# Transformer trunk: local and dilated attention, gated linear attention, two SwiGLU feed-forwards

A Trainium2 kernel in Tile, and a series of changes to it. Each change is traced through the code, then its result is given.

The kernel keeps the residual as eight 128-row blocks over 512 tokens and runs an attention phase, a SwiGLU phase, a gated linear attention phase and a second SwiGLU phase. The operands of `mm3`, `chunk_of` and `product` are split into a high and a low float32r part, and `mm3` and `chunk_of` sum three products of these parts in one PSUM bank. ScalarE makes the high parts and the activations, VectorE the low parts and elementwise sums, both evacuate PSUM, and DMA queues stream weights into rotating slots of tags such as "wf", from which the split parts go to "wh" and "wl". Tile generates the semaphores from the accesses to each tile, grants slots at first writes, and takes `high_priority` as a hint and the edges of `issue_after` as part of the order. In `down`, each output block sums 22 hidden tiles in a "pp" bank and adds the block that was kept in DRAM.

## The inputs

The reference program's inputs, by name, type and shape:

~~~text
x: float32 [1, 512, 1024]
attn_norm: float32 [2, 1024]
ffn_norm: float32 [2, 1024]
a_w_in: float32 [1, 1024, 9216]
a_q_norm: float32 [1, 3, 64]
a_k_norm: float32 [1, 3, 64]
a_w_out: float32 [1, 1024, 1024]
b_w_in: float32 [1, 1024, 3104]
b_w_gate_f: float32 [1, 16, 512]
b_gate_bias_f: float32 [1, 512]
b_w_gate_b: float32 [1, 16, 512]
b_gate_bias_b: float32 [1, 512]
b_out_norm: float32 [1, 4, 256]
b_w_out: float32 [1, 1024, 1024]
ffn_w_gate_up: float32 [2, 1024, 5632]
ffn_w_down: float32 [2, 2816, 1024]
~~~

## The kernel

This version passes the check below. Parts that the changes do not touch are left out, as marked.

~~~python
import math
from contextlib import ExitStack, contextmanager, nullcontext
from functools import partial
from itertools import chain
import numpy as np
import concourse.bacc as _bacc
import concourse.bass as bass
import concourse.tile as tile
from concourse import mybir
from concourse.bass_utils import run_bass_kernel_spmd
from concourse.masks import make_identity
F32 = mybir.dt.float32
F32R = mybir.dt.float32r
AF = mybir.ActivationFunctionType
ALU = mybir.AluOpType
AX = mybir.AxisListType
PSUM = bass.MemoryType.PSUM
DRAM = bass.MemoryType.DRAM
P = 128
D = 1024
S = 512
KT = D // P
NT = S // P
HEADS = 16
HD = 64
HID = 2816
NH = HID // P
EPS = 1e-6
BIG = 1e30
B_HEADS = 4
DV = 256
TAU = 16.0
AHEAD = 100
OUT = 300
class Trunk:
    def __init__(self, ctx, tc, ins):
        self.tc = tc
        self.nc = tc.nc
        self.ins = ins
        base = ctx.enter_context(tc.tile_pool(name="base", bufs=1))
        self.pools = {tag: (base, n) for tag, n in self.BASE.items()}
        self.ps = ctx.enter_context(tc.tile_pool(name="ps", bufs=1, space=PSUM))
        self.dr = ctx.enter_context(tc.tile_pool(name="dr", bufs=1, space=DRAM))
        self.n = 0
        self.visiting({})
    BASE = {"xs": 16, "h": 8, "wf": 2, "wh": 3, "wl": 3, "R": 1, "acc": 1, "sq": 1,
            "cols": 1, "ident": 1, "ones": 1, "eps": 1}
    ATTN = {"zq": 3, "qk": 8, "v": 8, "zs": 2, "wb": 2, "sm": 3, "pt": 4, "ob": 2, "on": 2, "ao": 4,
            "tab": 2, "masks": 1, "ms": 1, "Rc": 1, "ebias": 1, "mst": 1,
            "qv": 2, "qr": 2, "qtmp": 2, "st": 2, "t2": 2, "stn": 2, "st0": 2, "mw": 2, "mL": 5}
    FFN = {"Rc": 4, "wB": 2, "a": NH - KT}
    MIX = {"wA": 4, "sh": 4, "sl": 4, "g": 7}
    GLA = {"qk": 8, "r": 8, "v": 8, "wg": 1, "z": 1, "rs": 2, "A": 2, "qs": 6, "kT": 6, "e": 4, "y": 1, "c": 1, "wa": 4,
           "state": 6, "later": 1, "reset": 1, "Rc": 1, "mid": 2, "full": 4}
    PBUFS = {"pp": 4, "s": 2, "t": 1, "o": 1}
    @contextmanager
    def phase(self, name, bufs):
        outer = self.pools
        with self.tc.tile_pool(name=name, bufs=1, reuse_waits="tile") as pool:
            self.pools = {**outer, **{tag: (pool, n) for tag, n in bufs.items()}}
            yield
        self.pools = outer
    def t(self, tag, shape=(P, S), dt=F32):
        self.n += 1
        pool, bufs = self.pools[tag]
        return pool.tile(list(shape), dt, tag=tag, name=f"{tag}_{self.n}", bufs=bufs)
    def p(self, tag, shape=(P, S)):
        self.n += 1
        return self.ps.tile(list(shape), F32, tag=tag, name=f"p{tag}_{self.n}",
                            bufs=self.PBUFS[tag])
    def consts(self):
        nc, t = self.nc, self.t
        self.cols = t("cols", (P, 48))
        nc.sync.dma_start(self.cols, self.ins["cols"])
        self.ident = t("ident", (P, P))
        make_identity(nc, self.ident)
        nc.scalar.preload_act_table_set("natural_log_exp_and_others")
        self.eps = t("eps", (P, 1))
        nc.vector.memset(self.eps, EPS)
        self.ones = t("ones", (P, P), F32R)
        nc.vector.memset(self.ones.bitcast(F32), 1.0)
    def split(self, src, shape, tag_h, tag_l):
        nc = self.nc
        hi = self.t(tag_h, shape, F32R)
        lo = self.t(tag_l, shape, F32R)
        nc.scalar.activation(hi, src, AF.Copy)
        self.low = nc.vector.tensor_sub(lo, src, hi.bitcast(F32))
        return hi, lo
    def weight(self, dram, cols, tag=None):
        with self.tc.high_priority(offset=AHEAD):
            wf = self.t("wf", (P, cols))
            self.loaded = self.nc.sync.dma_start(wf, dram)
            return self.split(wf, (P, cols), tag or "wh", tag or "wl")
    def mm3(self, out, w, xs, start, stop):
        mm = self.nc.tensor.matmul
        for k, ((wh, wl), x) in enumerate(zip(w, xs)):
            for n, part in enumerate(x):
                mm(out, lhsT=wh, rhs=part, start=start and k + n == 0, stop=False)
        for k, ((wh, wl), x) in enumerate(zip(w, xs)):
            self.multiplied = mm(out, lhsT=wl, rhs=x[0], start=False, stop=stop and k == len(w) - 1)
    def rsqrt_small(self, out, v, tmp):
        nc = self.nc
        nc.scalar.activation(out, v, AF.Ln)
        nc.scalar.activation(out, out, AF.Exp, scale=-0.5)
        nc.vector.tensor_mul(tmp, out, out)
        nc.vector.tensor_mul(tmp, tmp, v)
        nc.vector.tensor_scalar(tmp, tmp, -0.5, 1.5, op0=ALU.mult, op1=ALU.add)
        nc.vector.tensor_mul(out, out, tmp)
    def rsqrt_wide(self, ss, count, tag):
# ... lines 110 to 113 left out
        v = self.t("e")
        nc.vector.tensor_scalar(v, ss, 1.0 / count, EPS, op0=ALU.mult, op1=ALU.add)
        y2 = self.t("e")
        nc.scalar.activation(y2, r, AF.Square)
        nc.vector.scalar_tensor_tensor(v, v, -0.5, y2, op0=ALU.mult, op1=ALU.mult)
        nc.vector.scalar_tensor_tensor(r, v, 1.5, r, op0=ALU.add, op1=ALU.mult)
        return r
    def gained(self, src, col, width=S):
        nc = self.nc
        xh = self.t("xs", (P, width), F32R)
        xl = self.t("xs", (P, width), F32R)
        nc.scalar.activation(xh, src, AF.Copy, scale=col)
        nc.vector.scalar_tensor_tensor(xl, src, col, xh.bitcast(F32),
                                       op0=ALU.mult, op1=ALU.subtract)
        return xh, xl
    def enter_norm(self, m, src, col):
        nc = self.nc
        self.x[m] = self.gained(src, col)
        self.add_square(m, src)
    def add_square(self, m, src, tag="sq"):
        nc = self.nc
        if m == 0:
            self.acc = self.t("acc")
            nc.scalar.activation(self.acc, src, AF.Square)
        else:
            sq = self.t(tag)
            nc.scalar.activation(sq, src, AF.Square)
            nc.vector.tensor_add(self.acc, self.acc, sq)
    def column_sums(self, ps, hi, lo):
        self.nc.tensor.matmul(ps, lhsT=self.ones, rhs=hi, start=True, stop=False)
        self.nc.tensor.matmul(ps, lhsT=self.ones, rhs=lo, start=False, stop=True)
    def finish_norm(self):
        ss = self.p("s")
        self.column_sums(ss, *self.split(self.acc, (P, S), "e", "e"))
        return self.rsqrt_wide(ss, D, "R")
# ... lines 149 to 169 left out
    def sum_parts(self, m, i, n=1):
        f, hi, lo = self.sums[m]
        self.on_act = self.nc.scalar.activation(hi[:, i:i + n], f[:, i:i + n], AF.Copy)
        self.on_dve = self.nc.vector.tensor_sub(lo[:, i:i + n], f[:, i:i + n], hi[:, i:i + n].bitcast(F32))
# ... lines 174 to 184 left out
    def last_sums(self):
        nc = self.nc
        for m in range(KT // 2):
            f = self.sums[m][0]
            nc.vector.tensor_sub(f[:, 2], f[:, 2], f[:, 3])
            nc.vector.scalar_tensor_tensor(f[:, 3], self.h[m + 4][:, 0:256], self.minus[:, m:m + 1], f[:, 1],
                                           op0=ALU.mult, op1=ALU.subtract)
            self.sum_parts(m, 2, 2)
    def token_norm(self):
# ... lines 194 to 202 left out
        return r
    def swiglu(self, layer, col_next, out_projection):
        with self.phase(f"ffn{layer}", self.FFN), self.phase(f"mix{layer}", self.MIX):
            acts = []
            self.col0 = 16 + 8 * layer
            self.x = [None] * KT
            self.sums = [None] * (KT // 2)
            if layer:
                with self.tc.issue_after(self.gated.ins):
                    self.nc.scalar.preload_act_table_set("natural_log_exp_and_others")
            out_projection()
            self.gate_up(layer, acts)
            self.down(layer, acts, col_next)
    def forms(self, dram, own, ahead=0):
# ... lines 217 to 219 left out
        started = ahead
        def load(block, tag, at=None, queue=nc.sync):
            raw[tag] = []
            for i in range(n):
                w = self.t(at or tag, (P, 1024))
                queue.dma_start(w, dram[block, i])
                raw[tag].append(w)
        def add(tag, block):
            for i in range(n):
                self.added = nc.gpsimd.dma_start(raw[tag][i], dram[block, i], accum_op=ALU.add)
        def ready(tag):
            return [self.split(w, (P, 1024), "wh", "wl") for w in raw[tag]]
        def sums(queue=nc.sync):
            load(0, "wA", queue=queue)
            add("wA", 2)
            load(3, "wB", queue=queue)
            raw["wC"] = raw["wB"]
            if not started:
                other_sum()
        def other_sum(queue=nc.sync):
            load(3, "wB", "wA", queue=queue)
            add("wB", 2)
        def first():
            if own and ahead:
                with self.tc.high_priority(offset=OUT):
                    sums(nc.gpsimd)
            if not own:
                load(0, "wA")
                return ready("wA")
            load(0, "wf")
            with nullcontext() if ahead else self.tc.issue_after(self.copied.ins):
                return ready("wf")
        def second():
            if own and not started:
                with self.tc.issue_after(self.added.ins):
                    sums()
            load(1, "wf")
            return ready("wf")
        def fifth():
            if not own:
                add("wA", 2)
                load(3, "wB")
                raw["wC"] = raw["wB"]
            elif started:
                other_sum(nc.gpsimd)
            return ready("wA")
        def sixth():
            if not own:
                load(2, "wf")
            for i in range(n):
                nc.vector.tensor_add(raw["wA"][i], raw["wA"][i], raw["wC"][i])
            return ready("wA")
        def third():
            add("wA", 1)
            return ready("wC")
        def seventh():
            if own:
                return ready("wB")
            for i in range(n):
                nc.vector.tensor_add(raw["wf"][i], raw["wf"][i], raw["wC"][i])
            return ready("wf")
        def fourth():
            return ready("wA")
        for step in (first, second, fifth, sixth, third, seventh, fourth):
            with self.tc.high_priority(offset=AHEAD + ahead):
                w = step()
            ahead = 0
            yield w
    def product(self, acc, x, w, width, start, apart=False):
        mm = self.nc.tensor.matmul
        per = 1024 // width
        last = KT // 2 - 1
        def high(i, k, wh):
            f = slice(k % per * width, (k % per + 1) * width)
            for x_part, first in zip(x[k], (start and k == 0, False)):
                mm(acc[i][:, 0:width], lhsT=x_part[:, i * P:(i + 1) * P], rhs=wh[:, f], start=first, stop=False,
                   skip_group_check=True)
        def low(i, k, wl):
            f = slice(k % per * width, (k % per + 1) * width)
            self.multiplied = mm(acc[i][:, 0:width], lhsT=x[k][0][:, i * P:(i + 1) * P], rhs=wl[:, f], start=False,
                                 stop=k == last, skip_group_check=True)
        for n, (wh, wl) in enumerate(w):
            ks = range(n * per, n * per + per)
            for group in ((0,), (1,)) if apart or n == len(w) - 1 else ((0, 1),):
                for i in group:
                    for k in ks:
                        high(i, k, wh)
                for i in group:
                    for k in ks:
                        low(i, k, wl)
    def gate_up(self, layer, acts):
        nc = self.nc
        ACT, DVE = nc.scalar.activation, nc.vector
# ... lines 313 to 318 left out
        self.kept = self.dr.tile([KT, P, S], F32, name=f"h_dram_{layer}")
# ... lines 320 to 322 left out
        turned = self.dr.tile([NH, 4, 32, 4, P], F32, name=f"turned_{layer}")
        def turn(half, done, ys):
            for n, y in enumerate(ys):
                f = slice(n * 256, (n + 1) * 256)
                DVE.transpose(y.rearrange("p b g j -> p g b j")[:, 2 * half:2 * half + 2],
                              done[:, :, f].rearrange("p i (b j) -> p i b j", j=32))
        def put(j, ys, queue):
            for n, y in enumerate(ys):
                c = 4 * j + 2 * n
                to = turned[c:c + 2].rearrange("c b i a e -> a i (c b) e")
                for r in range(4):
                    queue.dma_start(to[r], y[32 * r:32 * r + 32].rearrange("i b g j -> i b (g j)"))
        def get():
            c = len(acts)
            if c < min(4 * (j - 1), NH):
                a = self.t("h") if c < KT else late[c - KT]
                nc.sync.dma_start(a, turned[c].rearrange("b i a e -> (b i) (a e)"))
                acts.append(a)
        ys = None
        for j in range(6):
# ... lines 343 to 345 left out
            keep = lambda: self.t("g", (P, 2, S))
            def copy(src):
                out = keep()
                for i in range(2):
                    self.copied = ACT(out[:, i, 0:width], src[i][:, 0:width], AF.Copy)
                return out
# ... lines 352 to 358 left out
            def gates():
                for i in range(2):
                    e = g1[:, i, 0:width]
                    DVE.tensor_add(e, b2[i][:, 0:width], e)
                    ACT(e, e, AF.Silu, scale=R[:, i:i + 1])
# ... lines 364 to 382 left out
            def summed(i):
                DVE.tensor_add(h1[:, i, 0:width], b3[i][:, 0:width], h1[:, i, 0:width])
            def gated(i):
                e = h1[:, i, 0:width]
                DVE.scalar_tensor_tensor(e, e, R[:, 4 + i:5 + i], g1[:, i, 0:width], op0=ALU.mult, op1=ALU.mult)
# ... lines 388 to 393 left out
            if j == 0:
                with self.tc.issue_after(self.multiplied.ins):
                    R = self.token_norm()
# ... lines 397 to 426 left out
            turn(1, h2, ys)
        with self.tc.high_priority(offset=AHEAD), self.tc.issue_after(before.ins):
            early += [self.halves(acts[k], k) for k in range(2, 8)]
        j = 6
        for c in range(4 * j - 4 - len(acts)):
            get()
        put(5, ys, nc.sync)
        j = 7
        for c in range(NH - len(acts)):
            get()
        with self.tc.issue_after(silu.ins):
            nc.scalar.preload_act_table_set("natural_log_exp_and_others")
    def halves(self, a, k):
        nc = self.nc
        tag = "g" if k > 15 else "sl" if k > 11 else "sh" if k > 7 else "wB" if k > 5 else "wA"
        both = self.t(tag, (P, 1024), F32R)
        hi, lo = both[:, 0:S], both[:, S:]
        nc.scalar.activation(hi, a, AF.Copy)
        nc.vector.tensor_sub(lo, a, hi.bitcast(F32))
        return hi, lo
    def down_part(self, ps, layer, m, k, end, pairs):
        for k0, kn in ((0, 8), (8, 8), (16, 6)):
            if k0 <= k < min(end, k0 + kn):
                if k == k0:
                    self.down_w = self.weight(self.ins["down"][layer, m, :, k0 * P:(k0 + kn) * P], kn * P)
                wh, wl = self.down_w
                top = min(end, k0 + kn)
                w = [[part[:, (n - k0) * P:(n - k0 + 1) * P] for part in (wh, wl)] for n in range(k, top)]
                step = 1 if k or top > 2 else 2
                for n in range(0, top - k, step):
                    self.mm3(ps, w[n:n + step], pairs[k + n:k + n + step], k + n == 0, k + n + step == NH)
                k = top
        return ps, pairs
    def down(self, layer, acts, col_next):
        nc = self.nc
        ps, pairs = self.started
        for k in range(len(pairs), NH):
            pairs.append(self.halves(acts[k], k))
        self.x = [None] * KT
        banks = [ps, self.p("pp")]
        for end in (16, NH):
            for m in range(2):
                self.down_part(banks[m], layer, m, 16 if end == NH else 2 - 2 * m, end, pairs)
        for m in range(KT):
            if m < 2:
                ps = banks[m]
            else:
                ps = self.p("pp")
                self.down_part(ps, layer, m, 0, NH, pairs)
            h = self.t("h")
            nc.sync.dma_start(h, self.kept[m])
            self.h[m] = h
            order = "p (g a j) -> p a g j"
            nc.vector.tensor_add(h.rearrange(order, a=4, j=32), ps.rearrange("p (a g j) -> p a g j", a=4, j=32),
                                 h.rearrange(order, a=4, j=32))
            if col_next is not None:
                self.enter_norm(m, self.h[m], self.cols[:, col_next + m:col_next + m + 1])
    def attn_consts(self):
        nc, t = self.nc, self.t
        self.masks = t("masks", (P, 544))
        nc.sync.dma_start(self.masks, self.ins["masks"])
        rope = [t("on", (P, 2, 4, HD)) for _ in range(2)]
        for o in range(2):
            nc.sync.dma_start(rope[o], self.ins["rope"][o])
        gains = [t("ob", (P, 2, 3, HD)) for _ in range(2)]
        for i in range(2):
            nc.sync.dma_start(gains[i], self.ins["qk_gain"][i].partition_broadcast(P))
        self.tab = {}
        kinds = {"k": (0, (1, 1), (1, 2)), "q": (0, (0, 1), (0, 2)), "qk": (1, (0, 0), (1, 0))}
        for kind, (order, *parts) in kinds.items():
            tabs = []
            for i in range(2):
                tab = t("tab" if kind == "qk" else "qk", (P, 4, 2, HD))
                for half, (qk, g) in enumerate(parts):
                    gb = gains[i][:, qk, g, :].unsqueeze(1).to_broadcast([P, 4, HD])
                    nc.vector.scalar_tensor_tensor(
                        tab[:, :, half], gb, -0.125 if qk == 0 else 1.0, rope[order][:, i],
                        op0=ALU.mult, op1=ALU.mult)
                tabs.append(tab)
            self.tab[kind] = tabs
        ms = t("ms", (P, 12))
        half = t("mst", (P, 2, NT))
        for p in range(NT):
            for i in range(2):
                xt = t("v")
                nc.sync.dma_start(xt, self.ins["x_tok"][:, p, i * S:(i + 1) * S])
                nc.scalar.activation(xt, xt, AF.Square, accum_out=half[:, i, p:p + 1])
        nc.vector.tensor_add(ms[:, 0:4], half[:, 0], half[:, 1])
        msd = self.dr.tile([S], F32, name="ms_dram")
        for r in range(4):
            nc.sync.dma_start(msd.rearrange("(s r p) -> r s p", r=4, p=4)[r], ms[32 * r:32 * r + 32, 0:4])
        nc.sync.dma_start(ms[:, 4:8], msd.rearrange("(j i) -> i j", i=P))
        nc.sync.dma_start(ms[0:64, 8:9], msd[448:512].unsqueeze(1))
        nc.sync.dma_start(ms[64:128, 8:9], msd[0:64].unsqueeze(1))
        nc.sync.dma_start(ms[:, 9:12], msd[64:448].rearrange("(j i) -> i j", i=P))
        self.Rc = t("Rc", (P, 12))
        self.ebias = t("ebias", (P, 12))
        tmp = t("mst", (P, 12))
        for c in (slice(0, 4), slice(4, 12)):
            nc.vector.tensor_scalar(ms[:, c], ms[:, c], 1.0 / D, EPS, op0=ALU.mult, op1=ALU.add)
            nc.vector.tensor_scalar(self.ebias[:, c], ms[:, c], EPS, None, op0=ALU.mult)
            self.rsqrt_small(self.Rc[:, c], ms[:, c], tmp[:, c])
    def linear(self, dram):
        wh, wl = self.weight(dram, KT * P)
        ps = self.p("pp")
        for k in range(KT):
            c = slice(k * P, (k + 1) * P)
            self.mm3(ps, [(wh[:, c], wl[:, c])], [self.x[k]], k == 0, k == KT - 1)
        return ps
    def tick(self):
        self.ticks += 1
        visit = self.visits.pop(self.ticks, None)
        if visit:
            with self.tc.issue_after(self.multiplied.ins):
                visit()
    def visiting(self, visits):
        self.ticks, self.visits = 0, dict(visits)
    def chunk_of(self, dram, lhs, width=S, ready=None):
        nc = self.nc
        acc = [self.p("pp") for _ in range(NT)]
        per = 1024 // width
        if ready:
            per = 1
        for kk in range(KT // per):
            wh, wl = ready[kk] if ready else self.weight(dram[kk], 1024)
            for k in range(per * kk, per * kk + per):
                f = slice((k - per * kk) * width, (k - per * kk + 1) * width)
                for i in range(NT):
                    xh, xl = lhs(k, i)
                    a = acc[i][:, 0:width]
                    mm = nc.tensor.matmul
                    mm(a, lhsT=xh, rhs=wh[:, f], start=k == 0, stop=False)
                    mm(a, lhsT=xh, rhs=wl[:, f], start=False, stop=False)
                    self.multiplied = mm(a, lhsT=xl, rhs=wh[:, f], start=False, stop=k == KT - 1)
                    self.tick()
        return acc
    def tokens(self, off):
        return lambda k, i: [x[:, off + i * P:off + (i + 1) * P] for x in self.x[k]]
    def qk_chunk(self, kind, u):
        nc = self.nc
        off, rc = (64, 4) if kind == "qk" else (0, 0)
        acc = self.chunk_of(self.ins["a_w_" + kind][u], self.tokens(off), ready=self.ready)
        self.ready = None
        if self.masks is None:
            self.attn_consts()
        zs = self.t("zs", (P, NT, S))
        v = self.t("qv", (P, 4, 8))
        for i in range(NT):
            z = zs[:, i]
            with self.tc.high_priority(offset=0 if kind == "q" else AHEAD):
                nc.scalar.activation(z, acc[i], AF.Copy)
            sq = self.t("wb")
            nc.scalar.activation(sq, z, AF.Square)
            nc.vector.tensor_reduce(v[:, i], sq.rearrange("p (h d) -> p h d", d=HD), AX.X, ALU.add)
            nc.vector.tensor_scalar(v[:, i], v[:, i], 1.0 / HD, self.ebias[:, rc + i:rc + i + 1],
                                    op0=ALU.mult, op1=ALU.add)
        r = self.t("qr", (P, 4, 8))
        tmp = self.t("qtmp", (P, 4, 8))
# ... lines 585 to 622 left out
    def v_chunk(self, dram, rc, width=S):
# ... lines 624 to 632 left out
        return out
    def softmax(self, ps, spans, width, mask, stats):
        nc = self.nc
        sm = self.t("sm")
        for b, (lo, hi) in enumerate(spans):
            w = slice(b * width + lo, b * width + hi)
            if lo > 0:
                nc.vector.memset(sm[:, b * width:b * width + lo], 0.0)
            if hi < width:
                nc.vector.memset(sm[:, b * width + hi:(b + 1) * width], 0.0)
            n, l = stats[b]
            nc.vector.tensor_tensor_reduce(sm[:, w], ps[:, w], mask[:, lo:hi], 1.0, 3e38, ALU.add, ALU.min, n)
            nc.scalar.activation(sm[:, w], sm[:, w], AF.Exp, bias=n, scale=-1.0, accum_out=l)
        return sm
    def turned(self, pss, sms, count, width, finish):
        nc = self.nc
        def turn(a, n):
            c = n * width
            return nc.tensor.transpose(pss[a][:, n * P:(n + 1) * P], sms[a][:, c:c + P], self.ident)
        last = turn(1, count - 1)
        with self.tc.issue_after(last.ins):
            for n in range(count - 1):
                turn(1, n)
            for n in range(count):
                last = turn(0, n)
        with self.tc.issue_after(last.ins):
            self.run_later()
            self.weigh_pending()
        out = [None, None]
        for a in (1, 0):
            out[a] = finish(pss[a], sms[a])
        return out
    def finish_local(self, pt, sm):
        pts = self.t("pt")
        self.nc.scalar.activation(pts, pt, AF.Copy)
        return [[pts[:, (2 * b + c) * P:(2 * b + c + 1) * P] for c in range(2)] for b in range(2)]
    def finish_dilated(self, pt, sm):
# ... lines 670 to 680 left out
        return [[pts[:, c, b] for c in range(2)] for b in range(2)]
    def weigh(self, pts, po, vals, c0, i0):
        for b in range(2):
            for c in range(2):
                for a in range(2):
                    o = po[a * HD:(a + 1) * HD, (i0 + b) * P:(i0 + b + 1) * P]
                    self.nc.tensor.matmul(o, lhsT=vals(i0 + b, c, c0 + a * HD), rhs=pts[a][b][c],
                                          start=c == 0, stop=c == 1)
    def weigh_pending(self):
        if self.pending:
            pts, vals, c0, i0, then = self.pending
            self.pending = None
            if i0 == 0:
                self.po = self.p("o")
            self.weigh(pts, self.po, vals, c0, i0)
            if then:
                then(self.po)
    def turn_back(self, then, po):
        oT = self.t("ob")
        self.nc.scalar.activation(oT, po, AF.Copy)
        self.later.append(lambda: then(self.back(oT)))
    def back(self, oT):
        pt = self.p("t")
        for i in range(NT):
            self.nc.tensor.transpose(pt[:, i * P:(i + 1) * P], oT[:, i * P:(i + 1) * P], self.ident)
        return pt
    def run_later(self):
        later, self.later = self.later, []
        for step in later:
            step()
    def attend_dilated(self, u):
        nc = self.nc
        k = self.qk_chunk("k", u)
        v = self.v_chunk(self.ins["a_w_v"][u], 0)
        q1, q = self.qk_chunk("q", u)
        st = self.t("st", (P, NT, 2, 4))
        o_dram = []
        def store(pr, po):
            ob = self.t("ob", (P, 4, 4, 32))
            nc.vector.transpose(ob.rearrange("q r p j -> q p r j"), po.rearrange("q (p r s) -> q p r s", p=4, r=4))
            od = self.dr.tile([S * P], F32, name=f"o_dram_{u}_{pr}")
            for a in range(4):
                nc.gpsimd.dma_start(od.rearrange("(s t a d) -> a s t d", s=32, a=4, d=32)[a],
                                    ob[32 * a:32 * a + 32].rearrange("s r p j -> s (r p) j"))
            o_dram.append(od)
        for pr in range(2):
            for i0 in (0, 2):
                pss = [self.p("s") for _ in range(2)]
                for b in range(2):
                    i = i0 + b
                    tok = slice(i * P, (i + 1) * P)
                    for a in range(2):
                        r = slice(a * HD, (a + 1) * HD)
                        nc.tensor.matmul(pss[a][:, b * 160:b * 160 + P], lhsT=q1[pr][r, tok], rhs=k[r, pr, :, i],
                                         start=True, stop=True)
                    for g in range(4):
                        for a in range(2):
                            r = slice(a * HD, (a + 1) * HD)
                            nc.tensor.matmul(pss[a][32 * g:32 * g + 32, b * 160 + P:b * 160 + 160],
                                             lhsT=q[r, 2 + pr, g, i], rhs=k[r, 2 + pr, g, i], start=True, stop=True)
                sms = []
                for a in range(2):
                    stats = [[st[:, i0 + b, s, 2 * pr + a:2 * pr + a + 1] for s in range(2)] for b in range(2)]
                    sms.append(self.softmax(pss[a], [(0, 160)] * 2, 160, self.masks[:, 0:160], stats))
                pts = self.turned(pss, sms, 2, 160, self.finish_dilated)
                vals = lambda i, c, f: v[i][:, c * 256 + f:c * 256 + f + HD]
                self.pending = pts, vals, pr * P, i0, partial(store, pr) if i0 == 2 else None
        std = self.dr.tile([S * 8], F32, name=f"st_dram_{u}")
        for r in range(4):
            nc.gpsimd.dma_start(std.rearrange("(s r c) -> r s c", r=4, c=32)[r],
                                st[32 * r:32 * r + 32].rearrange("p a b c -> p (a b c)"))
        return o_dram, std
    def attend_local(self, u, qk, v, o_dram, std):
# ... lines 754 to 757 left out
        for pr in range(2):
            on = self.t("on")
            nc.gpsimd.dma_start(on.rearrange("p (j c) -> p j c", c=P),
                                o_dram[pr].rearrange("(j i c) -> i j c", i=P, c=P))
            st = self.t("st0", (P, 2, NT, 2))
            for i0 in (0, 2):
                pss = [self.p("s") for _ in range(2)]
                spans = [(64 if i == 0 else 0, 192 if i == 3 else 256) for i in (i0, i0 + 1)]
                for b, (lo, hi) in enumerate(spans):
                    i = i0 + b
                    key0 = i * P - 64 + lo
                    for a in range(2):
                        r = slice(a * HD, (a + 1) * HD)
                        tok, keys = slice(i * P, (i + 1) * P), slice(key0, key0 + hi - lo)
                        ps = pss[a][:, b * 256 + lo:b * 256 + hi]
                        nc.tensor.matmul(ps, lhsT=q[pr][r, tok], rhs=k[pr][r, keys], start=True, stop=True)
                sms = []
                for a in range(2):
                    stats = [[st[:, s, i0 + b, a:a + 1] for s in range(2)] for b in range(2)]
                    sms.append(self.softmax(pss[a], spans, 256, self.masks[:, 160:416], stats))
                yield
                pts = self.turned(pss, sms, 4, P, self.finish_local)
                c0 = (u if u < 2 else 0) * 256 + pr * P
                vals = lambda i, c, f: v[u][(i + c) % 4][:, f:f + HD]
                then = partial(self.turn_back, partial(self.combine, u, pr, far, st, on)) if i0 == 2 else None
                self.pending = pts, vals, c0, i0, then
        yield
    def combine(self, u, pr, far, st, on, po):
        nc = self.nc
        n1, l1 = (far[:, :, s, 2 * pr:2 * pr + 2] for s in range(2))
        n0, l0 = st[:, 0], st[:, 1]
        w = self.t("mw", (P, 3, NT, 2))
# ... lines 790 to 793 left out
        L = self.t("mL", (P, 2, NT, 2))
# ... lines 795 to 800 left out
        ob = self.t("ob")
        v4 = lambda ap: ap.rearrange("p (j a d) -> p j a d", a=2, d=HD)
        wb = lambda s: w[:, s].unsqueeze(3).to_broadcast([P, NT, 2, HD])
        nc.vector.tensor_mul(v4(ob), v4(po), wb(0))
        nc.vector.tensor_mul(v4(on), v4(on), wb(1))
        nc.vector.tensor_add(ob, ob, on)
        self.later.append(lambda: self.merged(self.back(ob)))
    def merged(self, pt):
        nc = self.nc
        if self.inputs_read:
            self.o.append(self.split(pt, (P, S), "xs", "xs"))
        else:
            ao = self.t("ao")
            nc.scalar.activation(ao, pt, AF.Copy)
            self.o.append(ao)
    def load_x(self, name, pad):
        self.x = []
        for m in range(KT):
            xf = self.t("on", (P, S + pad))
            self.nc.sync.dma_start(xf[:, pad:pad + S], self.ins[name][m])
            if pad:
                self.nc.sync.dma_start(xf[:, 0:64], self.ins[name][m][:, S - 64:S])
            self.x.append(self.gained(xf, self.cols[:, m:m + 1], S + pad))
    def first_tiles(self):
        ready = []
        self.x = []
        dram = self.ins["a_w_k"][0]
        for m in range(KT):
            if m in (0, 2, 4):
                room = self.t("zq", (P, 4, S))
            xf, wf = (room[:, m % 2 * 2], room[:, m % 2 * 2 + 1]) if m < 6 else (self.t("qk"), self.t("qk"))
            self.nc.sync.dma_start(xf, self.ins["xT_ph"][m])
            self.nc.sync.dma_start(wf, dram[m // 2][:, (m % 2) * S:(m % 2 + 1) * S])
            self.x.append(self.gained(xf, self.cols[:, m:m + 1]))
            ready.append(self.split(wf, (P, S), "wh", "wl"))
        return ready
    def attention(self):
        self.masks = None
        self.pending = None
        self.later = []
        with self.phase("attn", self.ATTN):
            self.ready = self.first_tiles()
            far = [self.attend_dilated(u) for u in range(4)]
            self.load_x("xT", 64)
            qk = [self.qk_chunk("qk", 0)]
            v = [self.v_chunk(self.ins["a_w_v0"], 8)] * 2
            self.o = []
            self.inputs_read = False
            qk.append(self.qk_chunk("qk", 1))
            units = chain.from_iterable(self.attend_local(u, qk, v, *far[u]) for u in range(4))
            visit = partial(next, units, None)
            both = lambda: (visit(), visit())
            visit()
            self.visiting({n: visit for n in (10, 24, 30)})
            qk.append(self.qk_chunk("qk", 2))
            self.visiting({n: visit for n in (4, 8, 20, 28)})
            qk.append(self.qk_chunk("qk", 3))
            with self.tc.issue_after(self.loaded.ins):
                self.load_h(self.ins["xT"], None)
            self.visiting({4: visit, 16: both, 30: visit})
            v.append(self.v_chunk(self.ins["a_w_v0b"][0], 8, 256))
            self.visiting({n: visit for n in (20, 30)})
            v.append(self.v_chunk(self.ins["a_w_v0b"][1], 8, 256))
            self.o = [self.split(e, (P, S), "xs", "xs") for e in self.o]
            self.inputs_read = True
            self.visiting({4: both, 10: visit, 16: visit, 22: visit, 28: visit})
            self.out_part(0)
            for _ in units:
                pass
            while self.pending or self.later:
                self.run_later()
                self.weigh_pending()
    def project(self, m, w, c0, xs):
        ps = self.p("pp")
        for k, x in enumerate(xs):
            c = slice((c0 + k) * P, (c0 + k + 1) * P)
            self.mm3(ps, [(w[0][:, c], w[1][:, c])], [x], k == 0, k == len(xs) - 1)
            self.tick()
        self.nc.vector.tensor_add(self.h[m], ps, self.h[m])
    def out_part(self, part):
        half = KT // 2
        for t in range(half):
# ... lines 883 to 889 left out
    def out_gla(self):
        for m in range(KT // 2):
            for n in (KT // 2 + m, m):
                self.project(n, self.weight(self.ins["b_w_out"][n], KT * P), 0, self.o)
                self.enter_blocks(n)
            self.pair_sums(m)
    def gla(self):
        with self.phase("gla", self.GLA):
            self.gla_body()
    def gla_body(self):
        nc = self.nc
        ACT, DVE = nc.scalar.activation, nc.vector
        lin = self.linear
        R = self.finish_norm()
# ... lines 904 to 946 left out
        o = [None] * 8
        def vals(half, visit):
            self.visiting({2 * NT: visit})
            acc = self.chunk_of(self.ins["b_w_v"][half], lambda kk, i: [x[:, i * P:(i + 1) * P] for x in self.x[kk]])
            for i in range(NT):
                vt = self.t("v")
                ACT(vt, acc[i], AF.Copy, scale=Rc[:, i:i + 1])
                v.append(vt)
        def gates(h):
            pss = [self.p("t"), self.p("o")]
            for d, ps in enumerate(pss):
                col = slice(d * S + h * P, d * S + (h + 1) * P)
                nc.tensor.matmul(ps, lhsT=wg[:, col], rhs=z, start=True, stop=True)
            return [weights(h, d, ps) for d, ps in enumerate(pss)]
# ... lines 961 to 1005 left out
        def scores(fwd, bwd):
            pf, *fwd = decay(*fwd)
            A = self.t("A")
            ACT(A, pf, AF.Copy)
            pb, *bwd = decay(*bwd)
            blocks = lambda ap: ap.rearrange("p (n c) -> p n c", c=P)
            DVE.copy_predicated(blocks(A), later.unsqueeze(1).to_broadcast([P, NT, P]),
                                blocks(pb))
            return A, fwd, bwd
# ... lines 1015 to 1061 left out
        def scaled(h, total, bank="o"):
            ps = self.p(bank)
            self.column_sums(ps, *total)
            rs = self.rsqrt_wide(ps, DV, "rs" if h < 2 else "v")
            for e in range(2):
                o[2 * h + e] = (o[2 * h + e], rs)
        def visit(steps):
            with self.tc.issue_after(self.multiplied.ins):
                return [step() for step in steps]
        r = []
        def gate_out(j):
            ps = lin(self.ins["b_w_r"][j])
            g = self.t("r")
            DVE.tensor_mul(g, ps, R)
            self.gated = ACT(g, g, AF.Silu)
            r.append(g)
        def proj(h, dst, base, sc):
            ps = lin(self.ins["b_w_qk"][base + h])
            dst[h] = self.t("qk")
            with self.tc.high_priority(offset=AHEAD):
                DVE.scalar_tensor_tensor(dst[h], ps, sc, R, op0=ALU.mult, op1=ALU.mult)
# ... lines 1083 to 1115 left out
def host(x, attn_norm, ffn_norm, a_w_in, a_q_norm, a_k_norm, a_w_out, b_w_in, b_w_gate_f, b_gate_bias_f,
         b_w_gate_b, b_gate_bias_b, b_out_norm, b_w_out, ffn_w_gate_up, ffn_w_down):
    def blocks(w):
        k, n = w.shape
        return np.ascontiguousarray(w.reshape(k // P, P, n // P, P).transpose(2, 1, 0, 3).reshape(n // P, P, k))
    def col(v):
        return v.reshape(-1, P).T
# ... lines 1123 to 1131 left out
    def chunks(parts):
        n = [np.ascontiguousarray(np.concatenate(p, axis=1).reshape(4, 2, P, 512).transpose(0, 2, 1, 3)).reshape(4, P, 1024)
             for p in parts]
        return np.stack(n)
# ... lines 1136 to 1172 left out
    m1 = np.abs(t[:, None] - t[None, :]) <= 64
    m2 = np.ones((P, 32), bool)
    c = np.arange(256)
    m0 = np.abs(i[:, None] + 64 - c[None, :]) <= 64
    same = (i[:, None] // 32 == i[None, :] // 32).astype(np.float32)
    a["masks"] = np.concatenate([np.where(np.concatenate([m1, m2, m0], 1), 0.0, BIG), same], 1).astype(np.float32)
    return a
def build(arrays, phases=("attn", "ffn0", "gla", "ffn1")):
    nc = _bacc.Bacc("TRN2", target_bir_lowering=False, num_devices=1)
    ins = {n: nc.dram_tensor(f"in_{n}_dram", v.shape, F32, kind="ExternalInput").ap() for n, v in arrays.items()}
    out = nc.dram_tensor("out_0_dram", (KT, P, S), F32, kind="ExternalOutput").ap()
    with tile.TileContext(nc) as tc, ExitStack() as ctx:
        k = Trunk(ctx, tc, ins)
        k.consts()
        if "attn" in phases:
            k.attention()
        if "ffn0" in phases:
            assert "attn" in phases
            k.swiglu(0, 8 if "gla" in phases else None, partial(k.out_part, 1))
        if "gla" in phases:
            if "ffn0" not in phases:
                k.load_h(ins["xT"], 8)
            k.gla()
        if "ffn1" in phases:
            assert "gla" in phases
            k.swiglu(1, None, k.out_gla)
        for m in range(KT):
            nc.sync.dma_start(out[m], k.h[m])
    return nc
def kernel(**inputs):
    arrays = host(**{n: np.asarray(v) for n, v in inputs.items()})
    nc = build(arrays)
    r = run_bass_kernel_spmd(nc, [{f"in_{n}_dram": v for n, v in arrays.items()}], core_ids=[0])
    o = np.asarray(r.results[0]["out_0_dram"]).reshape(D, S)
    return np.ascontiguousarray(o.T)[None]
~~~

## The check

Each version is built for the chip and then run in the instruction-level simulator with its race detector on. The run must end, and the outputs must be finite and agree with the reference within bounds. A version can fail by a data race (a PSUM bank conflict among them), a semaphore race, a deadlock, NaN or inf, wrong values, a read of memory that it has not written, or a refusal by the build. The simulator fills memory that was never written with NaN and refuses most reads of bytes that still belong to an earlier tile. Tile gives a tile its slot at its first write; tiles of one tag take their slots in the order in which the code first writes them, while other ready work may be reordered; a deadlock over slots is found when the kernel is built.

## Change 1, to the kernel above

~~~diff
--- before.py
+++ after.py
@@ -31,6 +31,7 @@
 DV = 256
 TAU = 16.0
 AHEAD = 100
+WARM = 17
 OUT = 300
 class Trunk:
     def __init__(self, ctx, tc, ins):
@@ -72,6 +73,12 @@
         nc, t = self.nc, self.t
         self.cols = t("cols", (P, 48))
         nc.sync.dma_start(self.cols, self.ins["cols"])
+        self.ones = t("ones", (P, P), F32R)
+        wide = self.t("acc", (P, 256), F32R)
+        nc.vector.memset(wide.bitcast(F32), 1.0)
+        ps = self.p("pp")
+        for _ in range(WARM):
+            nc.tensor.matmul(ps[:, 0:256], lhsT=wide[:, 0:P], rhs=wide, start=True, stop=True)
         self.ident = t("ident", (P, P))
         make_identity(nc, self.ident)
         nc.scalar.preload_act_table_set("natural_log_exp_and_others")
@@ -454,7 +461,7 @@
                 w = [[part[:, (n - k0) * P:(n - k0 + 1) * P] for part in (wh, wl)] for n in range(k, top)]
                 step = 1 if k or top > 2 else 2
                 for n in range(0, top - k, step):
-                    self.mm3(ps, w[n:n + step], pairs[k + n:k + n + step], k + n == 0, k + n + step == NH)
+                    self.mm3(ps, w[n:n + step], pairs[k + n:k + n + step], k + n == 0, k + n + step == end > 16)
                 k = top
         return ps, pairs
     def down(self, layer, acts, col_next):
@@ -472,7 +479,8 @@
                 ps = banks[m]
             else:
                 ps = self.p("pp")
-                self.down_part(ps, layer, m, 0, NH, pairs)
+                last = col_next is None and m == KT - 1
+                self.down_part(ps, layer, m, 0, NH - 3 if last else NH, pairs)
             h = self.t("h")
             nc.sync.dma_start(h, self.kept[m])
             self.h[m] = h
@@ -481,6 +489,22 @@
                                  h.rearrange(order, a=4, j=32))
             if col_next is not None:
                 self.enter_norm(m, self.h[m], self.cols[:, col_next + m:col_next + m + 1])
+        if col_next is None:
+            self.end_by_halves(pairs, h)
+    def end_by_halves(self, pairs, h):
+        wh, wl = self.down_w
+        w = [[part[:, n * P:(n + 1) * P] for part in (wh, wl)] for n in (3, 4, 5)]
+        self.h[KT - 1] = []
+        for f in range(2):
+            ps = self.p("pp", (P, 4, 64))
+            half = slice(64 * f, 64 * f + 64)
+            xs = [[x.rearrange("p (a c) -> p a c", a=4)[:, :, half] for x in pair] for pair in pairs[NH - 3:]]
+            self.mm3(ps, w, xs, True, True)
+            done = self.t("R" if f else "acc", (P, 256))
+            order = "p (g a j) -> p a g j"
+            self.nc.vector.tensor_add(done.rearrange(order, a=4, j=32), ps.rearrange("p a (g j) -> p a g j", j=32),
+                                      h[:, 256 * f:256 * f + 256].rearrange(order, a=4, j=32))
+            self.h[KT - 1].append(done)
     def attn_consts(self):
         nc, t = self.nc, self.t
         self.masks = t("masks", (P, 544))
@@ -1196,8 +1220,10 @@
         if "ffn1" in phases:
             assert "gla" in phases
             k.swiglu(1, None, k.out_gla)
-        for m in range(KT):
+        for m in range(KT - 1):
             nc.sync.dma_start(out[m], k.h[m])
+        for f, half in enumerate(k.h[KT - 1]):
+            nc.sync.dma_start(out[KT - 1][:, f * 256:f * 256 + 256], half)
     return nc
 def kernel(**inputs):
     arrays = host(**{n: np.asarray(v) for n, v in inputs.items()})
~~~

The change adds warm-up matmuls on a tile of tag "acc", requests "ones" twice, and finishes the last output block's final three hidden tiles in `end_by_halves` as two halves. Two things are to be checked: whether the "ones" and "acc" slots can be granted to every tile that is written, and whether the partial sums in `h` and `end_by_halves` cover each hidden tile exactly once.

The tag "ones" has one slot and two requests. No line writes the first tile, and a slot is granted at the first write, so the second tile gets it; `nc.vector.memset(self.ones.bitcast(F32), 1.0)` fills that tile and `column_sums` reads it. `wide` holds the "acc" slot until its 17 matmuls end, and they wait only for its memset and a "pp" bank. Then `self.acc` can have the slot. At the end `done` takes "acc" and "R" once each, and with `col_next` None `down` starts no other "acc" tile.

For the last block `end` is 19. The group at `k0 = 16` loads the weights of tiles 16 to 21, `top` is 19, so `down_part` sums tiles 0 to 18, and `k + n + step == end > 16` closes the group at 19. `end_by_halves` takes positions 3, 4 and 5 of `self.down_w` with `pairs[NH - 3:]`: tiles 19 to 21. Each half opens a fresh bank and fills the 256 columns from `256 * f`. All 22 tiles enter once.

Verdict: it passes the check.

Result: the version passed the check.

## Change 2, on top of change 1

~~~diff
--- before.py
+++ after.py
@@ -84,7 +84,6 @@
         nc.scalar.preload_act_table_set("natural_log_exp_and_others")
         self.eps = t("eps", (P, 1))
         nc.vector.memset(self.eps, EPS)
-        self.ones = t("ones", (P, P), F32R)
         nc.vector.memset(self.ones.bitcast(F32), 1.0)
     def split(self, src, shape, tag_h, tag_l):
         nc = self.nc
@@ -479,8 +478,7 @@
                 ps = banks[m]
             else:
                 ps = self.p("pp")
-                last = col_next is None and m == KT - 1
-                self.down_part(ps, layer, m, 0, NH - 3 if last else NH, pairs)
+                self.down_part(ps, layer, m, 0, NH, pairs)
             h = self.t("h")
             nc.sync.dma_start(h, self.kept[m])
             self.h[m] = h
~~~

The change removes the second "ones" request and has `down` run `down_part` over all `NH` hidden tiles for every later block, the last one included. Two things are to be checked: whether the memset of `self.ones` reaches the one tile that `column_sums` reads, and whether `h` and `end_by_halves` together add each hidden tile of the last block exactly once.

One request for "ones" remains, made ahead of `wide`. Its first write is `nc.vector.memset(self.ones.bitcast(F32), 1.0)`, which takes the tag's only slot. `column_sums` reads this same tile as `lhsT`, and Tile orders that read after the memset. This place holds.

In layer 1 `col_next` is None, and for `m = 7` the call is `self.down_part(ps, layer, m, 0, NH, pairs)`. The groups are 8, 8 and 6 tiles wide and `top` reaches 22, so `ps` sums hidden tiles 0 to 21, and `h` becomes the kept block plus all 22 products. `self.down_w` is left with the weights of tiles 16 to 21.

`end_by_halves` then takes n in `(3, 4, 5)`, which are tiles 19, 20 and 21, multiplies them by `pairs[NH - 3:]` in a fresh bank and adds the sum to that `h`. Three tiles, 384 of 2816 hidden units, enter twice in both halves. The `done` tiles are stored as `out[KT - 1]`, so features 896 to 1023 are wrong for all 512 tokens.

Verdict: it gives wrong values.

Result: the version gave wrong values.

~~~text
output 0 (1, 512, 1024): relative error 2.023e-02 (under 2e-2 is asked for); farthest at (0, 375, 976): -2.7043166160583496 for -3.687802314758301
~~~

## Change 3, to the kernel above

~~~diff
--- before.py
+++ after.py
@@ -31,6 +31,7 @@
 DV = 256
 TAU = 16.0
 AHEAD = 100
+WARM = 15
 OUT = 300
 class Trunk:
     def __init__(self, ctx, tc, ins):
@@ -71,7 +72,13 @@
     def consts(self):
         nc, t = self.nc, self.t
         self.cols = t("cols", (P, 48))
-        nc.sync.dma_start(self.cols, self.ins["cols"])
+        nc.scalar.dma_start(self.cols, self.ins["cols"])
+        self.ones = t("ones", (P, P), F32R)
+        wide = self.t("acc", (P, 256), F32R)
+        nc.vector.memset(wide.bitcast(F32), 1.0)
+        ps = self.p("pp")
+        for _ in range(WARM):
+            nc.tensor.matmul(ps[:, 0:256], lhsT=wide[:, 0:P], rhs=wide, start=True, stop=True)
         self.ident = t("ident", (P, P))
         make_identity(nc, self.ident)
         nc.scalar.preload_act_table_set("natural_log_exp_and_others")
~~~

The change moves the `cols` load to the scalar queue and adds fifteen warm-up matmuls from a memset tile of tag "acc", with an additional early request for "ones". Two things are to be checked: whether `self.ones` names a tile that receives its slot and is written before use, and whether the "acc" and "pp" slots taken for warm-up are released to later tiles.

`self.t("ones", (P, P), F32R)` now runs twice on a tag with one slot. Between the calls only `wide`, `ps`, `self.ident` and `self.eps` are written, so the first "ones" tile never has a first write and never takes the slot. The second call rebinds `self.ones`; the memset on the next line fills that tile, and `column_sums` reads it.

`wide` is written by one memset and read by 15 matmuls, and both it and `ps` are local to `consts`. The matmuls need nothing else, so they end and both slots are released. The next "acc" tile, `self.acc`, then has its slot. Of four "pp" banks the warm-up holds one; the first `chunk_of` can take three at once and the fourth after the warm-up, which waits for nothing in the chunk. Its `start=k == 0` overwrites whatever the warm-up left there.

The `cols` load is a plain copy, which the Trainium skill's DMA page allows on the scalar queue, and Tile makes `gained` wait for its completion.

Verdict: it passes the check.

Result: the version passed the check.
